# Hybrid block: state-space scan, gated branches, and routed experts with adaptive norms

A Trainium2 kernel in Tile, and a series of changes to it. Each change is traced through the code, then its result is given.

The front part normalises and modulates x, splits activations and weights into high and low float32r halves, and multiplies them pair by pair (`step`), each product of `hT` summing four kp into four `psg` banks. A state-space branch builds its operators with `expand`, runs `scan_in` and `scan_out` over four quarters of sixteen pairs, and is combined with a gated branch. The expert part ranks tokens, builds index tables, gathers rows, runs each of 32 experts through `ab_up` and `ab_down`, and scatters the results with an adding DMA. Large tiles share the 19 slots of tag H; weight halves, PSUM banks and scan states have small rings of their own. Waits between engines are generated from tile accesses, and in the expert part PE keeps the order written in the code.

## The inputs

The reference program's inputs, by name, type and shape:

~~~text
x: float32 [1, 512, 1024]
c: float32 [1, 1024]
ada_w: float32 [1, 1024, 6144]
ada_b: float32 [1, 6144]
norm1_g: float32 [1, 1024]
w_in: float32 [1, 1024, 3584]
ssm_a_re: float32 [1, 32, 64]
ssm_a_im: float32 [1, 32, 64]
ssm_log_dt: float32 [1, 32]
ssm_b_re: float32 [1, 32, 64, 16]
ssm_b_im: float32 [1, 32, 64, 16]
ssm_c_re: float32 [1, 32, 16, 64]
ssm_c_im: float32 [1, 32, 16, 64]
ssm_d: float32 [1, 512]
ssm_glu_w: float32 [1, 512, 512]
ssm_glu_b: float32 [1, 512]
w_branch_a: float32 [1, 512, 1024]
gmlp_ln_g: float32 [1, 512]
gmlp_ln_b: float32 [1, 512]
gmlp_ws: float32 [1, 8, 128, 128]
gmlp_bs: float32 [1, 8, 128]
w_branch_b: float32 [1, 512, 1024]
w_out: float32 [1, 1024, 1024]
norm2_g: float32 [1, 1024]
router_w: float32 [1, 1024, 32]
router_b: float32 [1, 32]
moe_w_in: float32 [1, 32, 1024, 2048]
moe_b_in: float32 [1, 32, 2048]
moe_w_out: float32 [1, 32, 1024, 1024]
moe_b_out: float32 [1, 32, 1024]
final_g: float32 [1024]
~~~

## The kernel

This version passes the check below. Parts that the changes do not touch are left out, as marked.

~~~python
import math
from contextlib import ExitStack, nullcontext
import concourse.bass as bass
import concourse.tile as tile
from concourse import mybir
from concourse.bass import ds
from concourse._compat import with_exitstack
F32 = mybir.dt.float32
F32R = mybir.dt.float32r
BF16 = mybir.dt.bfloat16
I32 = mybir.dt.int32
U32 = mybir.dt.uint32
AF = mybir.ActivationFunctionType
OP = mybir.AluOpType
MAGIC = 12582912.0
TWO_PI_A = 6.28125
TWO_PI_B = 0.0019350051879882812
TWO_PI_C = 2.0 * math.pi - TWO_PI_A - TWO_PI_B
INV_TWO_PI = 1.0 / (2.0 * math.pi)
LN2_A = 0.693359375
LN2_B = math.log(2.0) - LN2_A
EPS = 1e-6
RSQRT_MAGIC = 1597463007.0
S, D = 512, 1024
NE, TOPK, DE = 32, 4, 1024
SLOT = 32
RING = 19
PREFETCH = (10, 10, 10, 11, 12)
NBMAX = S // SLOT
LIMIT, ALPHA = 7.0, 1.702
def dap(src, offset, dims):
    return bass.AP(tensor=src.tensor, offset=src.offset + offset, ap=dims)
@with_exitstack
def tile_hybrid_block(ctx: ExitStack, tc: tile.TileContext, x, c, ada_w, ada_b, norm1_g, w_in,
# ... lines 35 to 40 left out
    PS = bass.MemoryType.PSUM
    const = ctx.enter_context(tc.tile_pool(name="const", bufs=1))
    big = ctx.enter_context(tc.tile_pool(name="big", bufs=RING))
    dram = ctx.enter_context(tc.tile_pool(name="dram", bufs=1, space=bass.MemoryType.DRAM))
    front = ExitStack()
    sm = front.enter_context(tc.tile_pool(name="sm", bufs=1))
    sst = ExitStack()
    ssm = sst.enter_context(tc.tile_pool(name="ssm", bufs=1, side="right"))
    wst = ExitStack()
    wsp = wst.enter_context(tc.tile_pool(name="wsp", bufs=3))
    psg = front.enter_context(tc.tile_pool(name="psg", bufs=4, space=PS))
    psm = front.enter_context(tc.tile_pool(name="psm", bufs=4, space=PS))
    def H(shape, dt=F32, name="h"):
        return big.tile(shape, dt, tag="H", name=name)
    def G():
        return psg.tile([128, 512], F32, tag="g", name="g")
    def M():
        return psm.tile([128, 512], F32, tag="m", name="m")
    jp = sm.tile([128, 128], I32, name="jp")
    gp.iota(jp, pattern=[[1, 128]], base=0, channel_multiplier=-1)
    ident = const.tile([128, 128], F32, name="ident")
    v.tensor_scalar(ident, jp, 0.0, None, op0=OP.is_equal)
    halfpi = const.tile([128, 1], F32, name="halfpi")
    v.memset(halfpi, math.pi / 2)
    iota_c = sm.tile([128, 128], F32, name="iota_c")
    gp.iota(iota_c, pattern=[[1, 128]], base=0, channel_multiplier=0,
            allow_small_or_imprecise_dtypes=True)
    ET = mybir.EngineType
# ... lines 69 to 71 left out
    rt, sml = ssm.tile([128, 128], F32, name="rt"), ssm.tile([128, 34], F32, name="sml")
    rows, cR = sm.tile([64, 128], F32, name="rows"), sm.tile([8, 128], F32, name="cR")
# ... lines 74 to 84 left out
    def quarter_rows(src, offset):
        t = wsp.tile([128, 256], F32, tag="rb", bufs=3, name="rb")
        gp.dma_start(t, dap(src, offset, [[256, 4], [0, 32], [1, 256]]))
        return t
    def ada_load(vec):
        t = []
        for kk in range(4):
            w = H([128, 2, 1024], name="adaw")
            sy.dma_start(w, dap(ada_w, 2 * kk * 128 * 6144 + vec * 1024,
                                [[6144, 128], [128 * 6144, 2], [1, 1024]]))
            t.append(w)
        return t
    def wload(src, width, k0, col, n=4):
        w = H([128, 4, 512], name="wraw")
        for k in range(0, 4, n):
            sy.dma_start(w[:, k:k + n],
                         dap(src, (k0 + k) * 128 * width + col, [[width, 128], [128 * width, n], [1, 512]]))
        return w
    def wloads(src, width, K, col):
        return [wload(src, width, k0, col) for k0 in range(0, K, 4)]
# ... lines 105 to 130 left out
    def rsqrt_steps(dst, ms, pool, n):
        t = pool.tile([128, n], F32, tag="rs_t", bufs=2, name="rs_t")
        u = pool.tile([128, n], F32, tag="rs_u", bufs=2, name="rs_u")
# ... lines 134 to 140 left out
    def rsqrt_of(dst, ms, pool, n):
        for _ in rsqrt_steps(dst, ms, pool, n):
            pass
    def split(dst_hi, dst_lo, src, lo=v):
        sc.activation(dst_hi, src, AF.Copy)
        lo.tensor_sub(dst_lo, src, dst_hi)
    later = []
    class Later:
        def __init__(self, engine):
            self.engine = engine
        def __getattr__(self, op):
            return lambda *a, **k: later.append(lambda: getattr(self.engine, op)(*a, **k))
    lv, ls = Later(v), Later(sc)
    def later_run(n):
        for f in later[:n]:
            f()
        del later[:n]
    def tt(shape, name):
        return ssm.tile([128] + list(shape), F32, name=name)
# ... lines 160 to 165 left out
    cT = sm.tile([128, 8], F32, name="cT")
    sc.activation(cT, cps[:, 0:8], AF.Silu)
    vecs = sm.tile([128, 36], F32, name="vecs")
# ... lines 169 to 186 left out
    ki = ssm.tile([128, 16], I32, name="ki")
# ... lines 188 to 193 left out
    def reduce_angle(dst, src, kt):
        lv.tensor_scalar(kt, src, INV_TWO_PI, MAGIC, op0=OP.mult, op1=OP.add)
        lv.tensor_scalar(kt, kt, MAGIC, None, op0=OP.subtract)
        lv.scalar_tensor_tensor(dst, kt, -TWO_PI_A, src, op0=OP.mult, op1=OP.add)
        lv.scalar_tensor_tensor(dst, kt, -TWO_PI_B, dst, op0=OP.mult, op1=OP.add)
        lv.scalar_tensor_tensor(dst, kt, -TWO_PI_C, dst, op0=OP.mult, op1=OP.add)
        lv.tensor_scalar(dst, dst, -math.pi, math.pi, op0=OP.max, op1=OP.min)
# ... lines 201 to 217 left out
    LB = tt([2, 4, 16], "LB")
    LC = tt([2, 4, 16], "LC")
# ... lines 220 to 223 left out
    def cmul(dr, di, ar, ai, br, bi, p, q):
        lv.tensor_mul(p, ar, br)
        lv.tensor_mul(q, ai, bi)
        lv.tensor_sub(dr, p, q)
        lv.tensor_mul(p, ar, bi)
        lv.tensor_mul(q, ai, br)
        lv.tensor_add(di, p, q)
# ... lines 231 to 253 left out
    CB = tt([2, 4, 16], "CB")
# ... lines 255 to 268 left out
    ssq8, ssq = sm.tile([128, 2, 4], F32, name="ssq8"), sm.tile([128, 4], F32, name="ssq")
# ... lines 270 to 274 left out
    cTr = sm.tile([128, 8, 32], F32, name="cTr")
# ... lines 276 to 278 left out
    rstd1 = sm.tile([128, 4], F32, name="rstd1")
    for _ in rsqrt_steps(rstd1, ssq, sm, 4):
        later_run(1)
    for i in range(4):
# ... lines 283 to 285 left out
        else:
            sc.activation(xt[i // 2][:, i % 2, :], xt[i // 2][:, i % 2, :], AF.Copy, scale=rstd1[:, i:i + 1])
        later_run(1)
    def ada_sum(w):
        ps = M()
        for k in range(8):
            for q in range(4):
                pe.matmul(ps[32 * q:32 * q + 32, 0:256], cTr[:, k, :],
                          w[k // 2][:, k % 2, 256 * q:256 * q + 256], start=(k == 0), stop=(k == 7))
        return ps
    def to_cols(row, name):
        ps = M()
        for j in range(2):
            pe.transpose(ps[:, 128 * j:128 * j + 128], row[:, 128 * j:128 * j + 128], ident)
        col = const.tile([128, 8], F32, name=name)
        v.tensor_copy(col.rearrange("p (q j) -> p q j", j=2),
                      ps[:, 0:256].rearrange("p (j q r) -> p q j r", j=2, q=4)[:, :, :, 0])
        return col
    splits, split_done = [], [0]
    def product(acts, channel_major, evac, raws, lo=gp):
        P = dict(acts=acts, cm=channel_major, evac=evac, ws={}, base=len(splits), n=len(acts) // 2)
        for kp in range(P["n"]):
            splits.append((P, kp, raws[kp // 2][:, 2 * (kp % 2):2 * (kp % 2) + 2, :], lo[kp] if type(lo) is list else lo))
        return P
    def split_to(n):
        for P, kp, raw, lo in splits[split_done[0]:n]:
            whi = wsp.tile([128, 2, 512], F32R, tag="whi", name="whi")
            wlo = wsp.tile([128, 2, 512], F32R, tag="wlo", name="wlo")
            split(whi, wlo, raw, lo)
            P["ws"][kp] = (whi, wlo)
        split_done[0] = max(split_done[0], min(n, len(splits)))
    def block(P, kp, m):
        whi, wlo = P["ws"][kp]
# ... lines 319 to 330 left out
    def step(P, kp, ahead=2, bank=G):
        if kp == 0:
            P["ps"] = [bank() for _ in range(4)]
        split_to(P["base"] + kp + 1 + ahead)
        for m in range(4):
            block(P, kp, m)
    def steps(P, ahead=2, bank=G):
        for kp in range(P["n"]):
            step(P, kp, ahead, bank)
    def expand(dre, dim, coef, xre, xim, tmp, k0, neg):
        def cc(i):
            return coef[:, i, :, k0:k0 + 4].rearrange("p t k -> p k t").unsqueeze(3).to_broadcast([128, 4, 4, 16])
        def xx(a_):
            return a_[:, k0:k0 + 4].unsqueeze(2).to_broadcast([128, 4, 4, 16])
        re, im, p, q = [tmp[:, n].rearrange("p (k t h) -> p k t h", k=4, t=4) for n in range(4)]
        v.tensor_mul(q, cc(1), xx(xim))
        v.tensor_mul(re, cc(0), xx(xre))
        v.tensor_sub(re, re, q)
        v.tensor_mul(p, cc(1), xx(xre))
        v.tensor_mul(im, cc(0), xx(xim))
        if neg:
            v.scalar_tensor_tensor(im, im, -1.0, p, op0=OP.mult, op1=OP.subtract)
        else:
            v.tensor_add(im, im, p)
        for d, s_ in ((dre, re), (dim, im)):
            for g in range(2):
                dv = d.rearrange("p k (t g h) -> p k t g h", t=4, g=2)
                sc.activation(dv[64 * g:64 * g + 64, :, :, g, :], s_[64 * g:64 * g + 64], AF.Copy)
    def operators_b(qd):
        expand(Be[qd][0], Be[qd][1], CB, bre, bim, ex[qd][:, 1], 4 * qd, False)
    def transposed_b(qd):
        for a_ in range(2):
            ps = M()
            for j in range(4):
                pe.transpose(ps[:, 128 * j:128 * j + 128], Be[qd][a_][:, j], ident)
            sc.activation(BT[a_][:, 4 * qd:4 * qd + 4].rearrange("p a b -> p (a b)"), ps, AF.Copy)
    def t2(shape=(128, 512), name="t2"):
        return wsp.tile(list(shape), F32, tag="t2", bufs=2, name=name)
    hhi = [H([128, 4, 512], F32R, name="hhi") for _ in range(2)]
    hlo = [H([128, 4, 512], F32R, name="hlo") for _ in range(2)]
    hT = [(hhi[k // 4][:, k % 4, :], hlo[k // 4][:, k % 4, :]) for k in range(8)]
    us = dram.tile([512, 4, 128], F32, name="us")
    zs = dram.tile([128, 16, 128], F32, name="zs")
    uT = []
    def evac_u(m, ps):
        if m == 0:
            uT.append(H([128, 4, 4, 128], name="uT"))
        sc.activation(uT[0][:, m], ps.rearrange("p (c t) -> p t c", t=4), AF.Copy)
        if m % 2:
            nc.scalar.dma_start(us[128 * m - 128:128 * m + 128].rearrange("(m p) t c -> p m t c", p=128),
                                uT[0][:, m - 1:m + 1])
    pu = product(hT, True, evac_u, raw_in[0], [gp, gp, v, v])
    gg = {}
    raw_in[1] = wloads(w_in, 3584, 8, 512)
    pgu = product(hT, False, lambda m, ps: sc.activation(gg[0][:, m], ps, AF.Gelu_apprx_tanh), raw_in[1], v)
    a1, sh1 = sm.tile([128, 8], F32, name="a1"), sm.tile([128, 8], F32, name="sh1")
    def ada_half(vec, half, bank):
        ps, w, hs = bank(), ada_h[vec, half], slice(4 * half, 4 * half + 4)
        for k in range(8):
            if k == 4:
                yield
            for q in range(4):
                pe.matmul(ps[32 * q:32 * q + 32, 0:128], cTr[:, k, :],
                          w[k // 4][:, k % 4, 128 * q:128 * q + 128], start=(k == 0), stop=(k == 7))
        row = t2(name="row")[:, 0:128]
        v.tensor_copy(row, ps[:, 0:128])
        yield
        ps = M()
        pe.transpose(ps[:, 0:128], row, ident)
        col = ps[:, 0:128].rearrange("p (q r) -> p q r", q=4)[:, :, 0]
        if vec:
            v.scalar_tensor_tensor(a1[:, hs], col, 1.0, b1_c[:, hs], op0=OP.add, op1=OP.add)
            later_run(1)
            v.tensor_mul(a1[:, hs], a1[:, hs], g1_c[:, hs])
        else:
            v.tensor_add(sh1[:, hs], col, b0_c[:, hs])
        yield
    low, hps = [None], {}
    def h_in(k):
        hps[k] = ps = M()
        for i in range(4):
            pe.transpose(ps[:, 128 * i:128 * i + 128], xt[i // 2][:, i % 2, 128 * k:128 * k + 128], ident)
    def h_low():
        if low[0]:
            v.tensor_sub(*low[0])
        low[0] = None
    def h_out(k):
        h32 = t2(name="h32")
        v.tensor_scalar(h32, hps[k], a1[:, k:k + 1], sh1[:, k:k + 1], op0=OP.mult, op1=OP.add)
        sc.activation(hT[k][0], h32, AF.Copy)
        h_low()
        low[0] = (hT[k][1], h32, hT[k][0])
    half_ = [ada_half(1, 0, G), ada_half(0, 0, G), ada_half(1, 1, M), ada_half(0, 1, M)]
    next(half_[0])
# ... lines 425 to 444 left out
    h_in(3)
    step(pu, 0, 0)
    h_out(2)
    h_out(3)
# ... lines 449 to 455 left out
    for qd in range(4):
        for a_ in range(2):
            gp.memset(Be[qd][a_], 0.0)
    BT = [H([128, 16, 128], name="BT") for _ in range(2)]
    step(pu, 1, 0)
    next(half_[2])
    h_in(4)
# ... lines 463 to 467 left out
    h_out(4)
    h_in(6)
    h_out(5)
    h_in(7)
    h_low()
    step(pu, 2)
    h_out(6)
    h_out(7)
    h_low()
    for a in range(2):
        ps = M()
        for blk in range(4):
            pe.transpose(ps[:, 128 * blk:128 * blk + 128],
                         cdup[:, a, blk].rearrange("p a b -> p (a b)"), ident)
        pv = ps.rearrange("p (k g h) -> p k g h", g=2, h=16)
        for h in range(2):
            sc.activation(csel[64 * h:64 * h + 64, a], pv[64 * h:64 * h + 64, :, h, :], AF.Copy)
    v.tensor_scalar(cneg, csel[:, 1], -1.0, None, op0=OP.mult)
    CC = [H([128, 16, 128], name="CC") for _ in range(2)]
    IM = H([128, 16, 4, 32], name="IM")
    for t in CC + [IM]:
        gp.memset(t, 0.0)
    step(pu, 3)
    for qd in range(2):
        operators_b(qd)
    step(pgu, 0)
    transposed_b(0)
    for qd in range(2, 4):
        operators_b(qd)
    def operators_c(qd):
        qs = slice(4 * qd, 4 * qd + 4)
        expand(CC[0][:, qs], CC[1][:, qs], LC, csel[:, 0], csel[:, 1], ex[qd][:, 1], 4 * qd, True)
    step(pgu, 1)
    transposed_b(1)
    for qd in range(2):
        operators_c(qd)
    step(pgu, 2)
    for qd in (2, 3):
        transposed_b(qd)
    kT = M()
    for qd in range(4):
        for j in range(4):
            pr = 4 * qd + j
            o, both = kT[32 * j:32 * j + 32, 128 * qd:128 * qd + 128], slice(pr - pr % 2, pr - pr % 2 + 2)
            for a, (cm, last) in enumerate(((csel[:, 0], False), (cneg, True))):
                pe.matmul(o, cm[:, both].rearrange("p a b -> p (a b)"), Be[qd][a][:, j],
                          start=not last, stop=last)
    kTs = t2(name="kTs")
    v.tensor_copy(kTs, kT)
    raw_in[2] = wloads(w_in, 3584, 8, 1024)
    pgv = product(hT, False, lambda m, ps: sc.activation(gg[1][:, m], ps, AF.Gelu_apprx_tanh), raw_in[2])
    U = H([128, 16, 128], name="U")
    for t in range(4):
        sy.dma_start(U[32 * t:32 * t + 32], dap(us, 128 * t, [[512, 32], [32 * 512, 16], [1, 128]]))
    pidx = ssm.tile([128, 4], F32, name="pidx")
    pi = sm.tile([128, 2], I32, name="pi")
    gp.iota(pi[:, 0:1], pattern=[[0, 1]], base=0, channel_multiplier=1)
    v.tensor_scalar(pi[:, 1:2], pi[:, 0:1], 4, 1, op0=OP.arith_shift_right, op1=OP.bitwise_and)
    v.tensor_copy(pidx[:, 1:2], pi[:, 1:2])
    v.tensor_scalar(pidx[:, 0:1], pidx[:, 1:2], -1.0, 1.0, op0=OP.mult, op1=OP.add)
    ct, st = H([128, 16, 128], name="ct"), H([128, 16, 128], name="st")
    icb = iota_c.unsqueeze(1).to_broadcast([128, 16, 128])
    for p0 in range(0, 16, 4):
        c_, s_ = ct[:, p0:p0 + 4], st[:, p0:p0 + 4]
        v.tensor_mul(c_, ph[:, p0:p0 + 4].unsqueeze(2).to_broadcast([128, 4, 128]), icb[:, 0:4])
        v.tensor_scalar(c_, c_, MAGIC, MAGIC, op0=OP.add, op1=OP.subtract)
        for pr in range(p0, p0 + 4):
            v.scalar_tensor_tensor(st[:, pr], iota_c, phh[:, pr:pr + 1], ct[:, pr], op0=OP.mult, op1=OP.subtract)
        for pr in range(p0, p0 + 4):
            v.scalar_tensor_tensor(st[:, pr], iota_c, phl[:, pr:pr + 1], st[:, pr], op0=OP.mult, op1=OP.add)
        v.tensor_scalar(s_, s_, -0.5, 0.5, op0=OP.max, op1=OP.min)
    gg[0] = gu = H([128, 4, 512], name="gu")
    step(pgu, 3)
    for p0 in range(0, 16, 4):
        c_, s_ = ct[:, p0:p0 + 4], st[:, p0:p0 + 4]
        sc.activation(c_, s_, AF.Abs)
        sc.activation(c_, c_, AF.Sin, scale=-6.2831845, bias=halfpi)
        sc.activation(s_, s_, AF.Sin, scale=6.2831845)
    kps = M()
    for qd in range(4):
# ... lines 548 to 550 left out
    for g in range(2):
        v.tensor_scalar(km[:, :, g].rearrange("p (k c) h -> p k c h", c=2), kpv, pidx[:, g:g + 1], None,
                        op0=OP.mult)
    v.tensor_mul(kd[96:128], ident[96:128, 96:128].unsqueeze(1).to_broadcast([32, 16, 32]),
                 d_c[96:128].unsqueeze(2).to_broadcast([32, 16, 32]))
    kmv = km.rearrange("p k g h -> p k (g h)")
    v.tensor_add(kmv[96:128], kmv[96:128], kd[96:128])
    for t in range(4):
        sy.dma_start(IM[0:32 * (t + 1), :, t, :], kmv[32 * (3 - t):128])
    state = {}
    def scan_in(qd):
        k0 = 4 * qd
        vps = []
        for a in range(2):
            ps = M()
            for j in range(4):
                pe.matmul(ps[:, 128 * j:128 * j + 128], BT[a][:, k0 + j], U[:, k0 + j], start=True, stop=True)
            vps.append(ps)
        cq, sq = [a[:, k0:k0 + 4].rearrange("p a b -> p (a b)") for a in (ct, st)]
        wk = H([128, 4, 512], name="wk")
        v.tensor_mul(wk[:, 0], vps[0], cq)
        v.tensor_mul(wk[:, 2], vps[1], sq)
        v.tensor_mul(wk[:, 1], vps[1], cq)
        v.tensor_mul(wk[:, 3], vps[0], sq)
        v.tensor_add(wk[:, 0], wk[:, 0], wk[:, 2])
        v.tensor_sub(wk[:, 1], wk[:, 1], wk[:, 3])
        for a in range(2):
            for j in range(4):
                js = slice(128 * j, 128 * j + 128)
                v.tensor_tensor_scan(wk[:, 2 + a, js], e4[:, k0 + j:k0 + j + 1].to_broadcast([128, 128]),
                                     wk[:, a, js], 0.0, op0=OP.mult, op1=OP.add)
        ss = wsp.tile([128, 2, 4, 129], F32, tag="ss", bufs=1, name="ss")
        v.memset(ss[:, :, :, 0:1], 0.0)
        sv = [ss[:, a, :, 1:129] for a in range(2)]
        z4, c4, s4 = [[b.rearrange("p (a b) -> p a b", a=4) for b in bb]
                      for bb in ([wk[:, 2], wk[:, 3]], [cq], [sq])]
        w4 = [wk[:, a].rearrange("p (a b) -> p a b", a=4) for a in range(2)]
        v.tensor_mul(w4[0], z4[0], c4[0])
        v.tensor_mul(w4[1], z4[1], s4[0])
        v.tensor_sub(sv[0], w4[0], w4[1])
        v.tensor_mul(w4[0], z4[0], s4[0])
        v.tensor_mul(w4[1], z4[1], c4[0])
        v.tensor_add(sv[1], w4[0], w4[1])
        state[qd] = ss
    def scan_out(qd):
        k0, ss = 4 * qd, state[qd]
        ps = M()
        for j in range(4):
            o = ps[:, 128 * j:128 * j + 128]
            pe.matmul(o, IM[:, k0 + j].rearrange("p a b -> p (a b)"), U[:, k0 + j], start=True, stop=False)
            pe.matmul(o, CC[0][:, k0 + j], ss[:, 0, j, 0:128], start=False, stop=False)
            pe.matmul(o, CC[1][:, k0 + j], ss[:, 1, j, 0:128], start=False, stop=True)
        zq = U[:, k0:k0 + 4]
        sc.activation(zq.rearrange("p a b -> p (a b)"), ps, AF.Gelu_apprx_tanh)
        nc.scalar.dma_start(zs[:, k0:k0 + 4], zq)
    sig = {}
    def gate(g, half, raws, lo=gp):
        sig[g, half] = t = H([128, 4, 512], name="sig")
        return product(hT, True, lambda m, ps, t=t: sc.activation(t[:, m], ps, AF.Sigmoid), raws, lo)
    step(pgv, 0)
    scan_in(0)
    for qd in range(2, 4):
        operators_c(qd)
    step(pgv, 1)
    raw_g = {}
    for g, half in ((0, 0), (0, 1)):
        raw_g[g, half] = wloads(w_in, 3584, 8, 1536 + 1024 * g + 512 * half)
    pg00 = gate(0, 0, raw_g[0, 0])
    pg01 = gate(0, 1, raw_g[0, 1], v)
    gg[1] = gv = H([128, 4, 512], name="gv")
    step(pgv, 2)
    step(pgv, 3)
    scan_in(1)
    step(pg00, 0)
    scan_out(0)
    step(pg00, 1)
    scan_in(2)
    step(pg00, 2)
    scan_out(1)
    step(pg00, 3)
    scan_in(3)
    step(pg01, 0)
    scan_out(2)
    step(pg01, 1)
    step(pg01, 2)
    scan_out(3)
    rows4 = dram.tile([4, 1024], F32, name="rows4")
    ada_w_ = {}
    def ada_row(vec, r):
        rv = quarter_rows(ada_b, 1024 * vec)
        g2_ = quarter_rows(norm2_g, 0) if vec == 4 else None
        ps = ada_sum(ada_w_[vec])
        if vec == 4:
            v.scalar_tensor_tensor(rv, ps[:, 0:256], 1.0, rv, op0=OP.add, op1=OP.add)
            v.tensor_mul(rv, rv, g2_)
        else:
            v.tensor_add(rv, ps[:, 0:256], rv)
        gp.dma_start(dap(rows4, 1024 * r, [[256, 4], [1, 256]]), rv[0:128:32, :])
        return rv
    wsr = H([128, 2, 8, 128], name="wsr")
# ... lines 651 to 655 left out
    raw_g[1, 0] = wloads(w_in, 3584, 8, 2560)
    pg10 = gate(1, 0, raw_g[1, 0], v)
    bst, mv = sm.tile([128, 4, 6], F32, name="bst"), sm.tile([128, 4, 2], F32, name="mv")
    for i in range(4):
        v.bn_stats(bst[:, i], gv[:, i])
    for i in range(4):
        v.bn_aggr(mv[:, i], bst[:, i])
    rstdv = sm.tile([128, 4], F32, name="rstdv")
    rsqrt_of(rstdv, mv[:, :, 1], sm, 4)
    gp.affine_select(wsr[:, 0], wsr[:, 0], pattern=[[0, 8], [-1, 128]], compare_op=OP.is_ge, fill=0.0,
                     base=0, channel_multiplier=1)
    for i in range(4):
        v.tensor_scalar(gv[:, i], gv[:, i], mv[:, i, 0:1], rstdv[:, i:i + 1], op0=OP.subtract, op1=OP.mult)
        v.tensor_mul(gv[:, i], gv[:, i], lnr[:, 0])
        v.tensor_add(gv[:, i], gv[:, i], lnr[:, 1])
    step(pg01, 3)
    for hh in range(2):
        ps = M()
        for j in range(4):
            pe.transpose(ps[:, 128 * j:128 * j + 128], wsr[:, 0, 4 * hh + j], ident)
        sc.activation(wsr[:, 1, 4 * hh:4 * hh + 4].rearrange("p a b -> p (a b)"), ps, AF.Copy)
    ada_row(2, 0)
    step(pg10, 0)
    step(pg10, 1)
    for hh in range(4):
        ps = M()
        for j in range(2):
            hd = 2 * hh + j
            hs = slice(64 * hd, 64 * hd + 64)
            o = ps[:, 256 * j:256 * j + 256].rearrange("p (n c) -> p n c", n=4)
            pe.matmul(o, wsr[:, 1, hd], gv[:, :, hs], start=True, stop=True)
            v.scalar_tensor_tensor(gu[:, :, hs], o, bs_c[:, hd:hd + 1], gu[:, :, hs], op0=OP.add, op1=OP.mult)
    step(pg10, 2)
    umhi, umlo = H([128, 4, 512], F32R, name="umhi"), H([128, 4, 512], F32R, name="umlo")
    for k in range(4):
# ... lines 691 to 700 left out
    def branch_b(half):
        t = sig[1, half]
        return product(umT, True, lambda m, ps: v.tensor_mul(t[:, m], ps, t[:, m]), raw_b[half], v)
    pb = [branch_b(0)]
    step(pg10, 3)
    ada_w_[3] = ada_load(3)
    g2r = ada_row(4, 1)
# ... lines 708 to 714 left out
    def evac_glu(m, ps):
        t = t2(name="gs")
        sc.activation(t, ps, AF.Sigmoid, bias=glu_bc[:, m:m + 1])
        v.tensor_mul(zt[:, m], t, zt[:, m])
        sc.activation(ahi[:, m], zt[:, m], AF.Copy)
# ... lines 720 to 756 left out
    mc = ctx.enter_context(tc.tile_pool(name="mc", bufs=1, side="right", reuse_waits="tile"))
# ... lines 758 to 768 left out
    qsel = mc.tile([128, 3, 128], F32, bufs=1, name="qsel")
    esel = mc.tile([128, 16], F32, bufs=1, name="esel")
# ... lines 771 to 788 left out
    acc = dram.tile([S + 64, 1024], F32, name="acc")
    hrow = dram.tile([S, 1024], F32, name="hrow")
    acc4, acc2 = acc.rearrange("t (q d) -> (t q) d", q=4), acc.rearrange("t (q d) -> (t q) d", q=2)
    hrow4, hrow2 = hrow.rearrange("t (q d) -> (t q) d", q=4), hrow.rearrange("t (q d) -> (t q) d", q=2)
    rc = mc.tile([128, 576], F32, name="rc")
# ... lines 794 to 823 left out
    W = {}
# ... lines 825 to 839 left out
    def prefetch(upto_):
        while loaded[0] < upto_ and next(loads, 1) is None:
            loaded[0] += 1
    gate2q = mc.tile([128, 256], F32, bufs=1, name="gate2q")
    gate2h = mc.tile([128, 512], F32, bufs=1, name="gate2h")
# ... lines 845 to 852 left out
    tri = sm.tile([128, 128], BF16, name="tri")
    v.tensor_scalar(tri, jp, 0.0, None, op0=OP.is_gt)
    ones = sm.tile([128, 128], BF16, name="ones")
    v.memset(ones, 1.0)
    pidf = sm.tile([128, 3], F32, name="pidf")
    pii = sm.tile([128, 2], I32, name="pii")
# ... lines 859 to 863 left out
    offs = mc.tile([128, 4], F32, name="offs")
# ... lines 865 to 870 left out
    reps = mc.tile([128, 5, 128], F32R, name="reps")
# ... lines 872 to 876 left out
    tok4 = sm.tile([128, 4], F32, name="tok4")
    for i in range(4):
        v.tensor_scalar(tok4[:, i:i + 1], ptok, float(128 * i + 1), None, op0=OP.add)
    hx = wsp.tile([128, 2, 4, 129], F32, tag="ss", bufs=1, name="hx").rearrange("p a b c -> p (a b c)")
    ssq2, rstd2 = sm.tile([128, 2, 4], F32, name="ssq2"), sm.tile([128, 4], F32, name="rstd2")
    lg = sm.tile([128, 4, 32], F32, name="lg")
    lps = {}
    m8, i8 = sm.tile([128, 4, 8], F32, name="m8"), sm.tile([128, 4, 8], U32, name="i8")
    wts, wsum, negm = [sm.tile([128, 4, n], F32, name=m) for n, m in ((4, "wts"), (1, "wsum"), (1, "negm"))]
    mk = hx[:, 512:768].bitcast(BF16).rearrange("p (i k e) -> p i k e", i=4, k=4)
    pos = mc.tile([128, 16], F32, name="pos")
# ... lines 888 to 891 left out
    pos2 = mc.tile([128, 16], F32, name="pos2")
    gp.tensor_copy(iota_l, iota_c)
    def transposes(i, j):
# ... lines 895 to 898 left out
        xT = wsp.tile([128, 512], F32, tag="t2", bufs=2, name="xT")
# ... lines 900 to 920 left out
    def norm(i):
        y = rstd2[:, i:i + 1]
        t, u = [sm.tile([128, 1], F32, tag=n, bufs=2, name=n) for n in ("rs1", "rs2")]
# ... lines 924 to 938 left out
    def scaled(i):
        xx = x2[i // 2][:, i % 2]
        h2 = xx if i < 3 else H([128, 1024], name="h2")
        sc.activation(h2, xx, AF.Copy, scale=rstd2[:, i:i + 1])
        nc.scalar.dma_start(hrow[128 * i:128 * i + 128], h2)
    def placed_from(i):
        pps = M()
        for j in range(i):
            for k in range(4):
                pe.matmul(pps[:, 0:32], ones, mk[:, j, k], start=(j == k == 0), stop=False)
        return pps
    def placed(i, pps):
        for k in range(4):
            pe.matmul(pps[:, 0:32], tri, mk[:, i, k], start=(i == k == 0), stop=(k == 3))
# ... lines 953 to 960 left out
    def one_hots(p_, n, i):
        ns = slice(4 * i, 4 * i + 4)
        return v.tensor_tensor(oh[:, ns, 0:n], iota_l[:, 0:n].unsqueeze(1).to_broadcast([128, 4, n]),
                               p_[:, ns].unsqueeze(2).to_broadcast([128, 4, n]), op=OP.is_equal)
    def positions(i, pps):
        ns = slice(4 * i, 4 * i + 4)
        yield v.tensor_mul(pps_e, mk[:, i], pps[:, 0:32].unsqueeze(1).to_broadcast([128, 4, 32]))
        yield v.reduce_sum(pos[:, ns], pps_e, axis=mybir.AxisListType.X)
        yield one_hots(pos, 64, i)
    def later_hots(ch):
        v.tensor_scalar(pos2, pos, float(64 - 128 * ch), None, op0=OP.add)
        for i in range(4):
            one_hots(pos2, 128, i)
    def spread(t, n, i):
        for k in range(4 * i, 4 * i + 4):
            pe.matmul(t[0:n, 0:96], oh[:, k, 0:n], rv[:, k].rearrange("p a e -> p (a e)"),
                      start=(k == 0), stop=(k == 15))
    def chain(*gens):
        for g in gens:
            yield from g
    def in_turn(*gens):
        gens = list(gens)
        while gens:
            gens = [g for g in gens if next(g, in_turn) is not in_turn]
# ... lines 985 to 1030 left out
    rt = ctx.enter_context(tc.tile_pool(name="rt", bufs=1, side="right", reuse_waits="tile"))
    tab0, tabp = [rt.tile([128, 1, 32, 3], I32, name=m) for m in ("tab0", "tabp")]
    tab1 = rt.tile([128, 4, 32, 3], I32, name="tab1")
    tabl = dram.tile([18, 128, 96], I32, name="tabl")
    nbt = rt.tile([1, 97], I32, name="nbt")
    nbf = sm.tile([1, 97], F32, name="nbf")
    pair4 = rt.tile([128, 32], mybir.dt.uint8, name="pair4")
    def tables(t, n, reps, tab, mul, o, ps_, tile_):
        N = tab.shape[1]
# ... lines 1040 to 1053 left out
    def front_tile(n):
        return sm.tile([128, 96], F32R, name=n) if n == "slt" else sm.tile([128, 64], F32, name=n)
# ... lines 1056 to 1070 left out
    xab = [rt.tile([128, 512], F32, name=f"xab{a}") for a in range(3)]
    xce = [rt.tile([128, 768], F32, name=f"xce{a}") for a in range(3)]
    gp.memset(xab[0], 0.0)
    front.close()
    mo = ctx.enter_context(tc.tile_pool(name="mo", bufs=2, reuse_waits="tile"))
    pab = ctx.enter_context(tc.tile_pool(name="pab", bufs=1, space=PS, reuse_waits="tile"))
    pcd = ctx.enter_context(tc.tile_pool(name="pcd", bufs=3, space=PS, reuse_waits="tile"))
    pst = ctx.enter_context(tc.tile_pool(name="pst", bufs=2, space=PS, reuse_waits="tile"))
    def mo_tile(n):
        if n == "slt":
            return mo.tile([128, 256], F32, tag="yc", bufs=2, name=n)[:, 0:96].bitcast(F32R)
        return mo.tile([128, 256], F32, tag={"iv": "g", "em": "u"}[n], bufs=1, name=n)[:, 0:128]
    def PT():
        return pst.tile([128, 512], F32, tag="pt", name="pt")
    def gather(dst, rows_, idx, n):
        gp.indirect_dma_start(out=dst, out_offset=None, in_=rows_,
                              in_offset=bass.IndirectOffsetOnAxis(ap=idx, axis=0),
                              bounds_check=n * S - 1, oob_is_err=False)
    single, pair = {}, {}
    def gather_first(e):
        single[e], pair[e] = [nc.values_load(nbt[0:1, o + e:o + e + 1], min_val=0, max_val=1) for o in (32, 64)]
        gather(xab[e % 3], hrow2, tab0[:, 0, e, 0:1], 2)
    def gather_more(e):
        x_ = xce[e % 3]
        with tc.If(single[e] > 0):
            gather(x_[:, 512:768], hrow4, tab1[:, 0, e, 0:1], 4)
        with tc.If(pair[e] > 0):
            gather(x_[:, 0:512], hrow2, tabp[:, 0, e, 0:1], 2)
    def transposed(src, n, tag, bufs, scaled=False):
        ps = PT()
        for j in range(n):
            pe.transpose(ps[:, 128 * j:128 * j + 128], src[:, 128 * j:128 * j + 128], ident)
        t = mo.tile([128, 128 * n], F32, tag=tag, bufs=bufs, name=tag)
        if scaled:
            w = 16 * n
            for k in range(8):
                o = 128 * (k % n) + w * (k // n)
                sc.activation(t[:, o:o + w], ps[:, o:o + w], AF.Identity, scale=g2c[:, k:k + 1], bias=sh2c[:, k:k + 1])
        else:
            sc.activation(t, ps[:, 0:128 * n], AF.Copy)
        return t.rearrange("p (a b) -> p a b", a=n)
    def swiglu(p, act):
        g, u, sg = [mo.tile([128, 256], F32, tag=t, bufs=1, name=t) for t in ("g", "u", "s")]
# ... lines 1114 to 1118 left out
        return act
    def biased(o, s_, n, cols_, first=True):
        return pe.matmul(o, s_, bhl[:, n, cols_], start=first, stop=False)
    def acts(n, tag):
        return [mo.tile([128, 256], F32, tag=tag, bufs=n, name="act") for _ in range(n)]
    def up_biases(sel, n, p):
        for u in range(2):
            biased(p[u], sel[:, 1 + u], n, slice(0, 512))
        return p
    def ab_up(xT, wi, p, between=None):
        for k, u in [(k, u) for k in range(4) for u in range(2)] + [(k, u) for u in range(2) for k in range(4, 8)]:
            if between and (k, u) == (7, 1):
                between()
            for g in range(2):
                pe.matmul(p[u][64 * g:64 * g + 64, :].rearrange("p (a b) -> p a b", a=2),
                          xT[:, k % 4, 64 * (k // 4):64 * (k // 4) + 64],
                          wi[k][:, :, 512 * g + 256 * u:512 * g + 256 * u + 256], start=False, stop=(k == 7))
    def out_biases(pd, sel, n):
        for u in range(2):
            biased(pd[:, 256 * u:256 * u + 256], sel[:, 1 + u], n, slice(512, 768), u == 0)
        return pd
    def ab_down(p, aT, j, wo, ks):
        for k in ks:
            for g in range(2):
                pe.matmul(p[64 * g:64 * g + 64, :], aT[:, k % 2, 16 * (k - k % 4):16 * (k - k % 4) + 64],
                          wo[k // 2 + j][:, k % 2, 512 * g:512 * g + 512], start=False, stop=(j == 1 and k == 5))
    def ab_out(pd, aT0, aT1, wo, row):
        ab_down(pd, aT0, 0, wo, (0, 1, 4, 5))
        aT1 = aT1()
        ab_down(pd, aT1, 1, wo, (0, 1, 4, 5))
        y = mo.tile([128, 512], F32, tag="yab", bufs=2, name="yab")
        v.scalar_tensor_tensor(y, pd, row[:, 2:3].bitcast(F32), gate2h, op0=OP.mult, op1=OP.mult)
        give(y, acc2, row[:, 1:2])
    def PC():
        return pcd.tile([128, 512], F32, tag="pc", name="pc")
    def c_up(xT, wi, sel, n, act):
        p = PC()
        biased(p, sel[:, 0], n, slice(0, 512))
        for k in range(8):
            for g in range(4):
                pe.matmul(p[32 * g:32 * g + 32, :].rearrange("p (a b) -> p a b", a=2),
                          xT[:, k % 2, 32 * (k // 2):32 * (k // 2) + 32], wi[k][:, :, 256 * g:256 * g + 256],
                          start=False, stop=(k == 7))
        return swiglu(p, act)
    def c_down(aT, wo, sel, n, row):
        p = PC()
        biased(p[:, 0:256], sel[:, 0], n, slice(512, 768))
        for k in range(8):
            for g in range(4):
                pe.matmul(p[32 * g:32 * g + 32, 0:256], aT[:, k % 2, 32 * (k // 2):32 * (k // 2) + 32],
                          wo[k // 2][:, k % 2, 256 * g:256 * g + 256], start=False, stop=(k == 7))
        y = mo.tile([128, 256], F32, tag="yc", bufs=2, name="yc")
        v.scalar_tensor_tensor(y, p[:, 0:256], row[:, 2:3].bitcast(F32), gate2q, op0=OP.mult, op1=OP.mult)
        give(y, acc4, row[:, 1:2])
    def give(y, rows_, icol):
        gp.indirect_dma_start(out=rows_, out_offset=bass.IndirectOffsetOnAxis(ap=icol, axis=0),
                              in_=y, in_offset=None, compute_op=OP.add)
    gather_first(0)
    for t in xab[1:] + xce:
        gp.memset(t, 0.0)
    def selectors(e):
        sel = mo.tile([128, 3, 128], F32R, tag="sel", bufs=2, name="sel")
        v.tensor_scalar(sel, qsel, esel[:, e % 16:e % 16 + 1], None, op0=OP.mult)
        return sel
    def rows_of(e):
        return transposed(xab[e % 3], 4, "xab", 2, True)
    def main_sums(e, sel):
        return up_biases(sel, e // 16, [pab.tile([128, 512], F32, tag=f"pu{u}", name="pu") for u in range(2)])
    def later_tables(ch):
        t = PT()
        if ch > 1:
            later_hots(ch)
        for i in range(4):
            spread(t, 128, i)
        s_ = rows_of(0) if ch == 1 else None
        tab = mo.tile([128, 512], F32, tag="yab", bufs=2, name="tl")[:, 0:384].bitcast(I32) if ch > 1 else None
        tab = tab.rearrange("p (n e w) -> p n e w", n=4, w=3) if ch > 1 else tab1
        tables(t, 128, rep32, tab, 4.0, 0, PT, mo_tile)
        if ch == 1:
            tables(t, 64, rep64, tabp, 2.0, 2, PT, mo_tile)
            v.copy_predicated(tab1[:, 0], pair4.unsqueeze(2).to_broadcast([128, 32, 3]), tab1[:, 2])
        gp.dma_start(tabl[4 * ch - 2:4 * ch + 2].rearrange("n p f -> p n f"), tab.rearrange("p n e w -> p n (e w)"))
        return s_
    ordered = tc.manual_schedule(engines={ET.PE})
    ordered.__enter__()
    xT0 = later_tables(1)
    sel0 = selectors(0)
    most = nc.values_load(nbt[0:1, 96:97], min_val=0, max_val=NBMAX)
    with tc.If(most > 6):
        for ch in (2, 3, 4):
            later_tables(ch)
    gather_more(0)
    gather_first(1)
    gather_more(1)
    first = dram.tile([1, 96], I32, name="first")
    nc.sync.dma_start(first, tab0[0:1].rearrange("p a e w -> p (a e w)"))
    prefetch(24)
    def expert(e, xT, sel, p):
        (wi, wo), n = W[e], e // 16
        x_ = xce[e % 3]
        if e + 2 < NE:
# ... lines 1220 to 1223 left out
        with tc.If(single[e] > 0):
            c_up(transposed(x_[:, 512:768], 2, "xc", 2, True), wi, sel, n, last[2])
        with tc.If(pair[e] > 0):
            pp = [PC(), PC()]
            xp = transposed(x_[:, 0:512], 4, "xab", 2, True)
            ab_up(xp, wi, up_biases(sel, n, pp))
            for t, a_ in zip(pp, last):
                swiglu(t, a_)
        aT, nxt = [], []
        def before_last():
            swiglu(p[0], act[0])
            aT.append(transposed(act[0], 2, "aab", 2))
            aT.append(out_biases(pab.tile([128, 512], F32, tag="pd", name="pd"), sel, n))
        def halfway():
            aT1 = transposed(act[1], 2, "aab", 2)
            if sel1 is not None:
                nxt.extend((rows_of(e + 1), sel1, main_sums(e + 1, sel1)))
            return aT1
        ab_up(xT, wi, p, before_last)
        swiglu(p[1], act[1])
        with tc.If(single[e] > 0):
            c_down(transposed(last[2], 2, "ac", 2), wo, sel, n, tab1[:, 0, e])
        with tc.If(pair[e] > 0):
            lT = [transposed(t, 2, "ac", 2) for t in last[0:2]]
            ab_out(out_biases(PC(), sel, n), lT[0], lambda: lT[1], wo, tabp[:, 0, e])
        ab_out(aT[1], aT[0], halfway, wo, tab0[:, 0, e])
        if e + 2 < NE:
            prefetch(12 * (e + 3))
        return nxt
    s_ = xT0, sel0, main_sums(0, sel0)
    for e in range(NE):
        s_ = expert(e, *s_)
    def after_five(n, j):
        e = j + 16 * n
        nb = nc.values_load(nbt[0:1, ds(e, 1)], min_val=0, max_val=NBMAX)
        with tc.If(nb > 5):
            wi, wo = [H([128, 2, 1024], name="wi") for _ in range(8)], [H([128, 2, 1024], name="wo") for _ in range(4)]
            for k, t in enumerate(wi):
                nc.sync.dma_start(t.rearrange("p a b -> p (a b)"),
                                  moe_w_in[0, ds(e, 1), 128 * k:128 * k + 128].rearrange("o p d -> (o p) d"))
            for k, t in enumerate(wo):
                for h in range(2):
                    r = 256 * k + 128 * h
                    nc.sync.dma_start(t[:, h], moe_w_out[0, ds(e, 1), r:r + 128].rearrange("o p d -> (o p) d"))
            sel = mo.tile([128, 3, 128], F32R, tag="sel", bufs=2, name="sel")
            v.tensor_scalar(sel, qsel, esel[:, ds(j, 1)], None, op0=OP.mult)
            with tc.For_i(5, nb, 1) as ib:
                cols = mo.tile([128, 3], I32, tag="lc", bufs=1, name="lc")
                gp.dma_start(cols, tabl.rearrange("n p (e w) -> n e p w", w=3)[ds(ib, 1), ds(e, 1)]
                             .rearrange("n e p w -> (n e p) w"))
                xl = mo.tile([128, 256], F32, tag="yc", bufs=2, name="xl")
                v.memset(xl, 0.0)
                gather(xl, hrow4, cols[:, 0:1], 4)
                al = mo.tile([128, 256], F32, tag="actc", bufs=3, name="al")
                c_up(transposed(xl, 2, "xc", 2, True), wi, sel, n, al)
                c_down(transposed(al, 2, "ac", 2), wo, sel, n, cols)
    with tc.If(most > 5):
        for n in range(2):
# ... lines 1282 to 1288 left out
    f16 = mo.tile([128, 4, 4], F32, bufs=1, name="fs")
# ... lines 1290 to 1302 left out
    sq = mo.tile([128, 1024], BF16, tag="g", bufs=1, name="sq")
    def final_square(i):
        sc.activation(sq, fin[i][:, 0], AF.Square, scale=1.0 / 32.0, accum_out=fs[:, i:i + 1])
    def final_mul(i, eng=v, lo=0, hi=1024):
        eng.tensor_mul(fin[i][:, 1, lo:hi], fin[i][:, 0, lo:hi], fg[:, lo:hi])
    def final_out(i, lo=0, hi=1024, eng=None):
        o, r = fin[i][:, 1, lo:hi], fr[:, i:i + 1]
        if eng is sc:
            sc.activation(o, o, AF.Copy, scale=r)
        else:
            v.tensor_scalar(o, o, r, None, op0=OP.mult)
    def final_store(i):
        nc.sync.dma_start(dap(out, i * 128 * 1024, [[1024, 128], [1, 1024]]), fin[i][:, 1])
# ... lines 1316 to 1335 left out
_INS = ['x', 'c', 'ada_w', 'ada_b', 'norm1_g', 'w_in', 'ssm_a_re', 'ssm_a_im', 'ssm_log_dt',
# ... lines 1337 to 1340 left out
def kernel(**inputs):
# ... lines 1342 to 1346 left out
    for name in _INS:
        a = np.ascontiguousarray(inputs[name])
        arrays[f"in_{name}"] = a
        args.append(nc.dram_tensor(f"in_{name}", a.shape, mybir.dt.from_np(a.dtype),
                                   kind="ExternalInput").ap())
    args.append(nc.dram_tensor("out", (1, S, D), F32, kind="ExternalOutput").ap())
# ... lines 1353 to 1357 left out
~~~

## The check

Each version is built for the chip and then run in the instruction-level simulator with its race detector on. The run must end, and the outputs must be finite and agree with the reference within bounds. A version can fail by a data race (a PSUM bank conflict among them), a semaphore race, a deadlock, NaN or inf, wrong values, a read of memory that it has not written, or a refusal by the build. The simulator fills memory that was never written with NaN and refuses most reads of bytes that still belong to an earlier tile. Tile gives a tile its slot at its first write; tiles of one tag take their slots in the order in which the code first writes them, while other ready work may be reordered; a deadlock over slots is found when the kernel is built.

## Change 1, to the kernel above

~~~diff
--- before.py
+++ after.py
@@ -379,10 +379,10 @@
         if m % 2:
             nc.scalar.dma_start(us[128 * m - 128:128 * m + 128].rearrange("(m p) t c -> p m t c", p=128),
                                 uT[0][:, m - 1:m + 1])
-    pu = product(hT, True, evac_u, raw_in[0], [gp, gp, v, v])
+    pu = product(hT, True, evac_u, raw_in[0])
     gg = {}
     raw_in[1] = wloads(w_in, 3584, 8, 512)
-    pgu = product(hT, False, lambda m, ps: sc.activation(gg[0][:, m], ps, AF.Gelu_apprx_tanh), raw_in[1], v)
+    pgu = product(hT, False, lambda m, ps: sc.activation(gg[0][:, m], ps, AF.Gelu_apprx_tanh), raw_in[1])
     a1, sh1 = sm.tile([128, 8], F32, name="a1"), sm.tile([128, 8], F32, name="sh1")
     def ada_half(vec, half, bank):
         ps, w, hs = bank(), ada_h[vec, half], slice(4 * half, 4 * half + 4)
@@ -474,6 +474,28 @@
     h_out(6)
     h_out(7)
     h_low()
+    for qd in range(4):
+        operators_b(qd)
+    ct, st = H([128, 16, 128], name="ct"), H([128, 16, 128], name="st")
+    icb = iota_c.unsqueeze(1).to_broadcast([128, 16, 128])
+    gp.tensor_mul(ct, ph.unsqueeze(2).to_broadcast([128, 16, 128]), icb)
+    lv.tensor_scalar(ct, ct, MAGIC, MAGIC, op0=OP.add, op1=OP.subtract)
+    for p0 in range(0, 16, 2):
+        for pr in range(p0, p0 + 2):
+            lv.scalar_tensor_tensor(st[:, pr], iota_c, phh[:, pr:pr + 1], ct[:, pr], op0=OP.mult, op1=OP.subtract)
+        for pr in range(p0, p0 + 2):
+            lv.scalar_tensor_tensor(st[:, pr], iota_c, phl[:, pr:pr + 1], st[:, pr], op0=OP.mult, op1=OP.add)
+    lv.tensor_scalar(st, st, -0.5, 0.5, op0=OP.max, op1=OP.min)
+    ls.activation(ct, st, AF.Abs)
+    ls.activation(ct, ct, AF.Sin, scale=-6.2831845, bias=halfpi)
+    ls.activation(st, st, AF.Sin, scale=6.2831845)
+    CC = [H([128, 16, 128], name="CC") for _ in range(2)]
+    IM = H([128, 16, 4, 32], name="IM")
+    for t in CC + [IM]:
+        gp.memset(t, 0.0)
+    step(pu, 3)
+    transposed_b(0)
+    step(pgu, 0)
     for a in range(2):
         ps = M()
         for blk in range(4):
@@ -1201,12 +1223,17 @@
         return s_
     ordered = tc.manual_schedule(engines={ET.PE})
     ordered.__enter__()
+    def spaced(p, s_, m):
+        for _ in range(m):
+            pe.matmul(p[:, 0:32], s_[:, 0], bhl[:, 0, 0:32], start=True, stop=True)
+        return p
     xT0 = later_tables(1)
     sel0 = selectors(0)
     most = nc.values_load(nbt[0:1, 96:97], min_val=0, max_val=NBMAX)
     with tc.If(most > 6):
         for ch in (2, 3, 4):
             later_tables(ch)
+        spaced(PT(), sel0, 62)
     gather_more(0)
     gather_first(1)
     gather_more(1)
@@ -1245,7 +1272,7 @@
             c_down(transposed(last[2], 2, "ac", 2), wo, sel, n, tab1[:, 0, e])
         with tc.If(pair[e] > 0):
             lT = [transposed(t, 2, "ac", 2) for t in last[0:2]]
-            ab_out(out_biases(PC(), sel, n), lT[0], lambda: lT[1], wo, tabp[:, 0, e])
+            ab_out(out_biases(spaced(PC(), sel, 5), sel, n), lT[0], lambda: lT[1], wo, tabp[:, 0, e])
         ab_out(aT[1], aT[0], halfway, wo, tab0[:, 0, e])
         if e + 2 < NE:
             prefetch(12 * (e + 3))
~~~

The change moves the low splits of pu and pgu to gpsimd, inserts earlier copies of the operator, ct/st, CC/IM and step blocks, and adds spaced matmuls. Two things are to be checked: whether pu's banks add each kp exactly once before evac_u's result is used, and whether step(pgu, 0), CC, IM and ct get psg and H slots while earlier tiles await their last accesses.

`pu` has `n` = 4 kp. `step(pu, 0, 0)`, `step(pu, 1, 0)` and `step(pu, 2)` come first; the new block adds `step(pu, 3)`, and the old `step(pu, 3)` still stands below it, after the csel transposes. The kp sequence is 0, 1, 2, 3, 3, so the last product is issued again into banks already evacuated. The slots are met first, while the kernel is built.

`psg` has `bufs=4`, and `pu` holds all four until its last access, now the second `step(pu, 3)`. Between the two calls `step(pgu, 0)` takes four new banks with `G()`, so its first matmul waits for a `pu` bank. The second `step(pu, 3)` is behind that matmul on PE, which keeps the written order here.

Scalar stops as well. `split_to` is called with 4 + 0 + 1 + 2 = 7, so `pgu` kp 2 wants a `whi`, while the three slots hold `pu` kp 3 and `pgu` kp 0 and 1. All three wait for PE's later matmuls, and the circle is closed.

Verdict: it deadlocks.

Result: the version deadlocked.

~~~text
DeadlockException: Deadlock detected!
Tile g_782 (needed by I-790, InstMatmult from kernel.py::328) is waiting for a slot of tag 'g' (without tag= or offset=, a tile's tag is its name) of pool 'psg' (bufs=4); all of that tag's slots are held by g_418, g_419, g_420, g_421.
Tile whi_786 (needed by I-788, InstActivation from kernel.py::145) is waiting for a slot of tag 'whi' (without tag= or offset=, a tile's tag is its name) of pool 'wsp' (bufs=3); all of that tag's slots are held by whi_646, whi_650, whi_735.
If the tiles on a line above must be live at the same time, raise bufs= for their tag or give some of them another tag.
  line 1380, in kernel: with tile.TileContext(nc) as tc:
~~~

## Change 2, to the kernel above

~~~diff
--- before.py
+++ after.py
@@ -668,15 +668,16 @@
         v.tensor_scalar(gv[:, i], gv[:, i], mv[:, i, 0:1], rstdv[:, i:i + 1], op0=OP.subtract, op1=OP.mult)
         v.tensor_mul(gv[:, i], gv[:, i], lnr[:, 0])
         v.tensor_add(gv[:, i], gv[:, i], lnr[:, 1])
-    step(pg01, 3)
+    step(pg01, 1)
     for hh in range(2):
         ps = M()
         for j in range(4):
             pe.transpose(ps[:, 128 * j:128 * j + 128], wsr[:, 0, 4 * hh + j], ident)
         sc.activation(wsr[:, 1, 4 * hh:4 * hh + 4].rearrange("p a b -> p (a b)"), ps, AF.Copy)
+    step(pg01, 2)
+    step(pg01, 3)
     ada_row(2, 0)
     step(pg10, 0)
-    step(pg10, 1)
     for hh in range(4):
         ps = M()
         for j in range(2):
@@ -1201,12 +1202,17 @@
         return s_
     ordered = tc.manual_schedule(engines={ET.PE})
     ordered.__enter__()
+    def spaced(p, s_, m):
+        for _ in range(m):
+            pe.matmul(p[:, 0:32], s_[:, 0], bhl[:, 0, 0:32], start=True, stop=True)
+        return p
     xT0 = later_tables(1)
     sel0 = selectors(0)
     most = nc.values_load(nbt[0:1, 96:97], min_val=0, max_val=NBMAX)
     with tc.If(most > 6):
         for ch in (2, 3, 4):
             later_tables(ch)
+        spaced(PT(), sel0, 62)
     gather_more(0)
     gather_first(1)
     gather_more(1)
@@ -1245,7 +1251,7 @@
             c_down(transposed(last[2], 2, "ac", 2), wo, sel, n, tab1[:, 0, e])
         with tc.If(pair[e] > 0):
             lT = [transposed(t, 2, "ac", 2) for t in last[0:2]]
-            ab_out(out_biases(PC(), sel, n), lT[0], lambda: lT[1], wo, tabp[:, 0, e])
+            ab_out(out_biases(spaced(PC(), sel, 5), sel, n), lT[0], lambda: lT[1], wo, tabp[:, 0, e])
         ab_out(aT[1], aT[0], halfway, wo, tab0[:, 0, e])
         if e + 2 < NE:
             prefetch(12 * (e + 3))
~~~

The change replaces the late step(pg01, 3) by steps 1, 2 and 3 around the wsr transposes, removes step(pg10, 1), and adds spaced matmuls in the expert part. Two things are to be checked: whether pg01's banks receive each kp exactly once over all its step calls, and whether pg10's banks hold the products of all four kp when they are evacuated.

`pg01` has four kp, each covering two 128-channel entries of `hT`. The calls are now `step(pg01, 0)`, 1 and 2 beside the scans, then 1, 2 and 3 around the `wsr` transposes. Only `kp == 0` takes fresh banks, and `P["ws"]` still names the halves of kp 1 and 2, so the repeats go to the same four banks before kp 3 closes the sum. The Trainium skill's PSUM page says that a matmul which does not open the group adds where the bit is set. The sum is kp 0 + 2·kp 1 + 2·kp 2 + kp 3.

`pg10` is called with kp 0, 2 and 3; the diff removes its only `step(pg10, 1)`. `split_to` still makes the halves of kp 1, but no matmul reads them, so 256 of 1024 channels are missing from its banks.

Both sums go through `AF.Sigmoid` into `sig[0, 1]` and `sig[1, 0]`, and `branch_b(0)` multiplies by the latter. Every slot is still handed on, because each late reader precedes the next split that wants its `whi`. The run ends with finite but wrong gates.

Verdict: it gives wrong values.

Result: the version gave wrong values.

~~~text
output 0 (1, 512, 1024): relative error 3.510e-01 (under 2e-2 is asked for); farthest at (0, 475, 940): -19.625669479370117 for 14.296477317810059
~~~

## Change 3, to the kernel above

~~~diff
--- before.py
+++ after.py
@@ -1201,12 +1201,17 @@
         return s_
     ordered = tc.manual_schedule(engines={ET.PE})
     ordered.__enter__()
+    def spaced(p, s_, m):
+        for _ in range(m):
+            pe.matmul(p[:, 0:32], s_[:, 0], bhl[:, 0, 0:32], start=True, stop=True)
+        return p
     xT0 = later_tables(1)
     sel0 = selectors(0)
     most = nc.values_load(nbt[0:1, 96:97], min_val=0, max_val=NBMAX)
     with tc.If(most > 6):
         for ch in (2, 3, 4):
             later_tables(ch)
+        spaced(PT(), sel0, 62)
     gather_more(0)
     gather_first(1)
     gather_more(1)
@@ -1245,7 +1250,7 @@
             c_down(transposed(last[2], 2, "ac", 2), wo, sel, n, tab1[:, 0, e])
         with tc.If(pair[e] > 0):
             lT = [transposed(t, 2, "ac", 2) for t in last[0:2]]
-            ab_out(out_biases(PC(), sel, n), lT[0], lambda: lT[1], wo, tabp[:, 0, e])
+            ab_out(out_biases(spaced(PC(), sel, 5), sel, n), lT[0], lambda: lT[1], wo, tabp[:, 0, e])
         ab_out(aT[1], aT[0], halfway, wo, tab0[:, 0, e])
         if e + 2 < NE:
             prefetch(12 * (e + 3))
~~~

The change adds spaced, which issues extra small matmuls into a PT bank after the later tables and into the PC bank that out_biases then fills. Two things are to be checked: whether the start=True matmul of out_biases leaves nothing of spaced's products in that PC bank's sums, and whether the unread PT tile gets and gives back its pst slot under the manual PE order.

`spaced(PC(), sel, 5)` issues five matmuls with `start=True, stop=True` into columns 0 to 31 and returns the same bank. `out_biases` then writes columns 0 to 255 with `start=True` (`u == 0`) and 256 to 511 with `start=False`. The Trainium skill's PSUM page says that such a start clears the written bits of the whole 2 KiB bank in the quadrants it writes, and overwrites its own outputs. All 128 partitions are covered, so columns 0 to 31 receive the bias alone. Columns 256 to 511 were never touched by `spaced`, and find clear bits. Matmuls complete in program order, so the five come first, and `ab_down` adds to clean sums.

The `PT()` tile takes one of the two `pst` slots at its first matmul. Earlier `pst` tiles are read by vector or scalar work that stands before it in the code, so a slot comes free. Its only accesses are 62 matmuls reading `sel0`, which vector has written, and `bhl`; after the last it is given back. The next transposes into `pst` are behind those matmuls on PE, so no wait points forward.

Verdict: it passes the check.

Result: the version passed the check.
